# A change to a kernel

A Trainium2 kernel in raw Bass. Each change is traced through the code before it is run; then its result is given, and at the end why.

## The inputs

From the reference program:

~~~python
D_MODEL = 1024
BATCH = 1
SEQ = 1024
DEPTH = 1
DEC_BATCH = 8
DEC_SEQ = 4
PAST_LEN = 1024
PAGE_SIZE = 128
HEAD_DIM = 64
NSA_HEADS = 8
NSA_GROUPS = 2
NSA_HPG = NSA_HEADS // NSA_GROUPS
RET_HEADS = 4
RET_DK = 64
RET_DV = 64
MEM_HEADS = 4
N_MEM = 256
CMP_BLK = 32
CMP_STRIDE = 16
CMP_HID = 256
SLC_BLK = 64
N_SEL = 16
WINDOW = 512
Q_BLK = 128
RET_CHUNK = 128
N_EXPERTS = 32
TOP_K = 4
D_FF = 1024
SWIGLU_LIMIT = 7.0
SWIGLU_ALPHA = 1.702
MOE_BLK = 128
EPS = 1e-6
NEG = -1e30
BIG = 1e9
ROPE_BASE = 10000.0
SLC_RATIO = SLC_BLK // CMP_STRIDE
CMP_OVL = CMP_BLK // CMP_STRIDE - 1
NSA_Q_COLS = NSA_HEADS * HEAD_DIM
NSA_KV_COLS = 2 * NSA_GROUPS * HEAD_DIM
NSA_GATE_COLS = 3 * NSA_HEADS
RET_QK_COLS = RET_HEADS * RET_DK
RET_V_COLS = RET_HEADS * RET_DV
MEM_Q_COLS = MEM_HEADS * HEAD_DIM
SPLIT_SIZES = (NSA_Q_COLS, NSA_KV_COLS, NSA_KV_COLS, NSA_KV_COLS, NSA_GATE_COLS,
               RET_QK_COLS, RET_QK_COLS, RET_V_COLS, RET_V_COLS, MEM_Q_COLS)
~~~

The reference program's inputs, by name, type and shape:

~~~text
x_prompt: float32 [1, 1024, 1024]
x_sample: float32 [8, 4, 1024]
mem_prompt: float32 [1, 256, 1024]
cache_cmp_kv: float32 [1, 80, 128, 2, 2, 64]
cache_slc_kv: float32 [1, 80, 128, 2, 2, 64]
cache_win_kv: float32 [1, 8, 512, 2, 2, 64]
state_ret: float32 [1, 8, 4, 64, 64]
cache_mem_kv: float32 [1, 8, 256, 2, 4, 64]
page_table: int32 [8, 8]
norm1_g: float32 [1, 1024]
w_in: float32 [1, 1024, 2584]
q_norm_g: float32 [1, 64]
k_norm_cmp_g: float32 [1, 64]
k_norm_slc_g: float32 [1, 64]
k_norm_win_g: float32 [1, 64]
cmp_pe_k: float32 [1, 32, 64]
cmp_w1_k: float32 [1, 2048, 256]
cmp_w2_k: float32 [1, 256, 64]
cmp_pe_v: float32 [1, 32, 64]
cmp_w1_v: float32 [1, 2048, 256]
cmp_w2_v: float32 [1, 256, 64]
ret_norm_g: float32 [1, 64]
mem_norm_g: float32 [1, 1024]
w_mem_kv: float32 [1, 1024, 512]
mem_q_norm_g: float32 [1, 64]
mem_k_norm_g: float32 [1, 64]
w_out: float32 [1, 1024, 1024]
norm2_g: float32 [1, 1024]
w_router: float32 [1, 1024, 32]
b_router: float32 [1, 32]
w_up: float32 [1, 32, 1024, 2048]
b_up: float32 [1, 32, 2048]
w_down: float32 [1, 32, 1024, 1024]
b_down: float32 [1, 32, 1024]
~~~

## The kernel

This version passes the check below. Parts that the changes do not touch are left out, as marked.

~~~python
import concourse.bass as bass
from concourse import mybir
from contextlib import ExitStack
ALU = mybir.AluOpType
ACT = mybir.ActivationFunctionType
AX = mybir.AxisListType
F32 = mybir.dt.float32
BF16 = mybir.dt.bfloat16
I32 = mybir.dt.int32
P = 128
D = 1024
KC = D // P
S = 1024
PT = S // P
DB, QS = 8, 4
SR = DB * QS
T = S + SR
NT = PT + 1
HD = 64
G, HPG = 2, 4
# ... lines 21 to 23 left out
CQ, CKC, CKS, CKW, CGT, CRQ, CRK, CRV, CRG, CMQ = 0, 512, 768, 1024, 1280, 1304, 1560, 1816, 2072, 2328
EPS = 1e-6
NEG = -1e30
NCMP = 63
# ... lines 28 to 31 left out
NE, TOPK, FF = 32, 4, 1024
ALPHA, LIMIT = 1.702, 7.0
CAP = 176
WIDTHS = tuple(max(min(CAP, 180 - 4 * r), 168 - 2 * r, P) for r in range(NE))
NWIDE = sum(w > P for w in WIDTHS)
OB = 128
OB_MAX = -(-(T - P) // OB)
NOB = max(min((T * TOPK - n) // OB, n * OB_MAX) for n in range(1, NE + 1))
NG = -(-CAP // 32)
PAD = 32 * NG
TROWS = -(-(T + PAD) // 256) * 256
def shape_tables():
# ... lines 44 to 63 left out
    dn = p[None, None, :] - p[:, None, None]
# ... lines 65 to 75 left out
    for pair in range(2):
# ... lines 77 to 82 left out
    dn = a[None, :] - a[:, None]
    ds = np.zeros((P, 4, SR))
# ... lines 85 to 98 left out
    tok, gc = (p // 32) * QS + rq, (p % 32) // QS
# ... lines 100 to 108 left out
    at, packed = {}, []
# ... lines 110 to 119 left out
    tok = np.full((P, NT), T, np.int32)
# ... lines 121 to 128 left out
def rows(t):
    return SR if t == PT else P
def bc(ap, n):
    return ap.unsqueeze(2).broadcast_to([ap.shape[0], ap.shape[1], n])
def phase_project(nc, k):
    i, o, at, C = k.i, k.o, k.at, k.C
# ... lines 135 to 139 left out
    with ExitStack() as ctx:
        sb = lambda n, s, d=F32: ctx.enter_context(nc.sbuf_tensor(n, s, d))
        ps = lambda n, s, d=F32: ctx.enter_context(nc.psum_tensor(n, s, d))
        sem = k.sem
# ... lines 144 to 254 left out
        def _(pe):
            ident = C[:, at["ident"]]
# ... lines 257 to 421 left out
        def _(dve):
            n_dc = [0]
            def link(ins):
                n_dc[0] += 1
                ins.then_inc(s_dc, 1)
                dve.wait_ge(s_dc, n_dc[0])
# ... lines 428 to 440 left out
            def norm(t):
# ... lines 442 to 470 left out
                src = zz[:R, CRQ:CRQ + 512].rearrange("p (h x) -> p h x", x=32)
# ... lines 472 to 483 left out
            def retention(t):
# ... lines 485 to 488 left out
                for pair in range(2):
                    ins = nc.vector.scalar_tensor_tensor(out=Rst[:, pair, :], in0=Rst[:, pair, :],
# ... lines 491 to 508 left out
def phase_compress(nc, k):
    i, o, at, C, B = k.i, k.o, k.at, k.C, k.B
# ... lines 511 to 514 left out
    with ExitStack() as ctx:
        sb = lambda n, s, d=F32: ctx.enter_context(nc.sbuf_tensor(n, s, d))
        ps = lambda n, s, d=F32: ctx.enter_context(nc.psum_tensor(n, s, d))
        sem = k.sem
# ... lines 519 to 555 left out
        def load_pages(eng, gi, pool):
            b0, nb = SRC[gi]
            for b in range(nb):
                for pg in range(PAGES):
# ... lines 560 to 563 left out
                    src = i["cache_cmp_kv"][0, bass.ds(page, 1)].rearrange("o (m r) k g d -> (o m) r (k g) d", r=2)
                    h = 64 * (pg % 2)
                    dst = x2[h:h + 64, b, pg // 2].rearrange("p a (r d) -> p r a d", r=2)
# ... lines 567 to 621 left out
        def _(pe):
            ident = C[:, at["ident"]]
# ... lines 624 to 688 left out
            def link(ins):
                n_dc[0] += 1
                ins.then_inc(s_dc, 1)
                dve.wait_ge(s_dc, n_dc[0])
# ... lines 693 to 719 left out
def phase_prompt(nc, k):
    i, o, at, C, B = k.i, k.o, k.at, k.C, k.B
    wide = lambda x: UNITS[x][1] >= 4 and UNITS[x][0] in ("L", "W")
    win = lambda qt: list(range(max(0, qt - 4), qt + 1))
    UNITS = []
# ... lines 725 to 750 left out
    NPT, LAG = 4, 2
# ... lines 752 to 756 left out
    with ExitStack() as ctx:
        sb = lambda n, s, d=F32: ctx.enter_context(nc.sbuf_tensor(n, s, d))
        ps = lambda n, s, d=F32: ctx.enter_context(nc.psum_tensor(n, s, d))
        sem = k.sem
# ... lines 761 to 772 left out
        s_sc, s_nm, s_ex, s_p = sem("scores_done"), sem("neg_max_ready"), sem("exp_done"), sem("p_scaled")
        s_t, s_te = sem("p_transposed"), sem("pT_evicted")
        s_pv, s_o = sem("value_step_done"), sem("attn_out_copied")
        s_dc, s_out, s_z = sem("prompt_dve_chain"), sem("ret_state_stored"), sem("zero_ready")
# ... lines 777 to 782 left out
        def _(sp):
            sp.dma_start(o["ret_p"].rearrange("l b (i a) d e -> (l b a d) i e", a=2), k.Rst[:]).then_inc(s_out, 16)
            sp.dma_start(k.slot_dram.rearrange("e (r s) w -> (e r) (s w)", r=4), i["empty_slots"].rearrange("e (r s) w -> (e r) (s w)", r=4)).then_inc(s_out, 16)
            sp.wait_ge(s_z, 1)
            for rows_dram in (k.acc_dram, k.h_dram):
                sp.dma_start(rows_dram[T:T + PAD, :].rearrange("(b p) d -> p b d", p=PAD // 2),
                             zero[:PAD // 2].unsqueeze(1).broadcast_to([PAD // 2, 2, D])).then_inc(s_out, 16)
            sp.wait_ge(s_out, 64)
        @block.gpsimd
        def _(pool):
            nc.gpsimd.memset(zero[:], 0.0).then_inc(s_z, 1)
        @block.tensor
        def _(pe):
            ident = C[:, at["ident"]]
            def scores(x):
# ... lines 798 to 814 left out
                else:
                    kT, first = (k.ksT, 0) if kind == "L" else (k.kwT, win(qt)[0])
# ... lines 817 to 827 left out
                    else:
# ... lines 829 to 833 left out
                        for gg in range(G):
# ... lines 835 to 837 left out
                            if gg == 0:
                                mm.then_inc(s_sc, 1)
                mm.then_inc(s_sc, 1)
# ... lines 841 to 860 left out
            def values(y):
# ... lines 862 to 864 left out
                src = PTs[y % NPT]
# ... lines 866 to 899 left out
        def _(act):
            def exponentials(x):
# ... lines 902 to 909 left out
                if kind == "M":
                    if qt:
                        act.wait_ge(s_t, last_step[("M", qt - 1, 0)] + 1)
                    for h in range(4):
                        c0 = 512 * (h % 2) + 256 * (h // 2)
                        ins = nc.scalar.activation(Pm[:, h, :], t[:, c0:c0 + 256], ACT.Exp, bias=nm[:, r, h:h + 1],
                                                   accum_out=den[:, r, h:h + 1])
                    ins.then_inc(s_ex, 1)
# ... lines 918 to 922 left out
                for g in range(G):
                    if wide(x) and g:
                        act.wait_ge(s_nm, ex_by[x])
                    src = sc[g][:, 0:w] if wide(x) else t[:, 512 * g:512 * g + w]
                    ins = nc.scalar.activation(pbuf(qt, c)[:, g, b:b + w], src, ACT.Exp, bias=nm[:, r, g:g + 1],
                                               accum_out=den[:, r, g:g + 1])
                    if wide(x) or g:
                        ins.then_inc(s_ex, 1)
            def evict(y):
# ... lines 932 to 938 left out
                nc.scalar.copy(PTs[y % NPT][:w, 0:n], ptp[y % 2][:w, 0:n]).then_inc(s_te, 1)
            nc.scalar.activation(k.gate[:, 0:PT, :], k.gate[:, 0:PT, :], ACT.Sigmoid).then_inc(s_sg, 1)
            nc.scalar.activation(k.gate[:SR, PT, :], k.gate[:SR, PT, :], ACT.Sigmoid).then_inc(s_sg, 1)
# ... lines 942 to 949 left out
        def _(dve):
            n_dc = [0]
            def link(ins):
                n_dc[0] += 1
                ins.then_inc(s_dc, 1)
                dve.wait_ge(s_dc, n_dc[0])
            def maxima(x):
                kind, qt, c = UNITS[x]
                t, r = sc[x % 2], x % 4
                dve.wait_ge(s_sc, ex_by[x] - wide(x))
# ... lines 960 to 962 left out
                if kind == "C":
# ... lines 964 to 967 left out
                    ins = nc.vector.tensor_tensor(Pc[:], s3, bc(cst[:, 0, :], NCMP), ALU.add)
                elif kind == "M":
                    ins = red(nm[:, r, :].rearrange("p (i a) -> p a i", a=2), t[:].rearrange("p (a i n) -> p a i n", a=2, i=2))
                elif not wide(x):
                    ins = red(nm[:, r, 0:2], t[:].rearrange("p (g n) -> p g n", g=G)[:, :, 0:width(kind, qt)])
                else:
                    red(nm[:, r, 0:1], sc[0][:, 0:width(kind, qt)]).then_inc(s_nm, 1)
                    dve.wait_ge(s_sc, ex_by[x])
                    ins = red(nm[:, r, 1:2], sc[1][:, 0:width(kind, qt)])
                ins.then_inc(s_nm, 1)
            def scale(x):
# ... lines 979 to 981 left out
                if kind == "C":
# ... lines 983 to 989 left out
                    ins = nc.vector.tensor_tensor(Pc[:], Pc[:], bc(cst[:, 2, :], NCMP), ALU.mult)
                elif kind == "M":
                    link(nc.vector.reciprocal(rs[:, r, :], den[:, r, :]))
                    ins = nc.vector.tensor_tensor(Pm[:], Pm[:], bc(rs[:, r, :], 256), ALU.mult)
                else:
                    link(nc.vector.reciprocal(rs[:, r, 0:G], den[:, r, 0:G]))
                    w, b = width(kind, qt), base(kind)
                    for g in range(G):
                        p = pbuf(qt, c)[:, g, b:b + w]
                        gt = (g * HPG + c) * 3 + (1 if kind == "L" else 2)
                        ins = nc.vector.tensor_scalar(p, p, rs[:, r, g:g + 1], k.gate[:, qt, gt:gt + 1], ALU.mult, ALU.mult)
                ins.then_inc(s_p, 1)
# ... lines 1002 to 1011 left out
            nc.vector.tensor_copy(identb[:], C[:, at["ident"]])
# ... lines 1013 to 1017 left out
            nc.vector.tensor_copy(cmpb[:], B[:, at["cmpmask"]].rearrange("p (t n) -> p t n", t=PT)).then_inc(s_m, 1)
            dve.wait_ge(s_sg, 2)
            copied = 0
            for x in range(len(AT)):
                first = x < len(UNITS) and not wide(x)
# ... lines 1023 to 1035 left out
def load_caches(eng, k, st, pool):
    for b in range(DB // 2):
        bb = DB // 2 * st + b
        for pg in range(PAGES):
# ... lines 1040 to 1043 left out
            src = k.i["cache_slc_kv"][0, bass.ds(page, 1)].rearrange("o t k g d -> (o t) (k g d)")
            eng.dma_start(k.nat[:, b, pg, :], src).then_inc((k.s_cache, k.s_cache_pool)[pool][st], 16)
# ... lines 1046 to 1057 left out
def phase_sample(nc, k):
    i, o, at, C, B = k.i, k.o, k.at, k.C, k.B
    NB = DB // 2
    SL, NS, WN, NW, CM = 0, 1024, 1056, 1568, 1600
    with ExitStack() as ctx:
        sb = lambda n, s, d=F32: ctx.enter_context(nc.sbuf_tensor(n, s, d))
        ps = lambda n, s, d=F32: ctx.enter_context(nc.psum_tensor(n, s, d))
        sem = k.sem
# ... lines 1066 to 1082 left out
        s_z, s_q = sem("queries_zeroed"), sem("queries_spread")
# ... lines 1084 to 1106 left out
        def _(pe):
            ident = C[:, at["ident"]]
            def turn(st, r):
                for j in range(NTR[st]):
# ... lines 1111 to 1114 left out
                    for m in range(4):
                        if st == 2:
                            src = nat_m[r][:, m % 2, (m // 2) * P:(m // 2 + 1) * P]
                        else:
                            src = nat[:, r, 4 * j + m, 0:P] if j < 2 else natw[:, r, m, 0:P]
                        mm = nc.tensor.transpose(tp[n % 3][:, m, :], src, ident)
                    mm.then_inc(s_t, 1)
            def score(st, r):
# ... lines 1123 to 1126 left out
                first, last = r == 0, r == len(rows_of[st]) - 1
# ... lines 1128 to 1140 left out
            for st in range(3):
# ... lines 1142 to 1167 left out
                if st < 2:
# ... lines 1169 to 1176 left out
                    nc.tensor.transpose(tp[0][:NCMP, 2, :], Pr[:, CM:], ident).then_inc(s_pt, 1)
# ... lines 1178 to 1204 left out
        def evict_keys(eng, copy, st, r, e):
            for j in range(NTR[st]):
# ... lines 1207 to 1212 left out
                copy(kT[r % 2][:, 512 * j:512 * j + 512], tp[n % 3][:].rearrange("p a b -> p (a b)")).then_inc(s_te[e], 1)
# ... lines 1214 to 1231 left out
        def _(pool):
            nc.gpsimd.memset(Qz[:], 0.0)
            nc.gpsimd.memset(Qf[:], 0.0)
            nc.gpsimd.memset(k.qT[:, :, 512:1024], 0.0).then_inc(s_z, 1)
# ... lines 1236 to 1238 left out
        def _(dve):
            n_dc = [0]
            def link(ins):
                n_dc[0] += 1
                ins.then_inc(s_dc, 1)
                dve.wait_ge(s_dc, n_dc[0])
            nc.vector.memset(imp[:], 0.0)
            nc.vector.memset(pen[:], 0.0)
            dve.wait_ge(s_z, 1)
            for st in range(2):
                for g in range(G):
                    h = slice(64 * g, 64 * g + 64)
                    src = k.qT[h, :, S + 16 * st:S + 16 * st + 16].rearrange("p c (b q) -> p b c q", q=QS)
# ... lines 1252 to 1263 left out
            for st in range(3):
# ... lines 1265 to 1318 left out
                else:
# ... lines 1320 to 1326 left out
                    for a in range(2):
                        h = slice(64 * a, 64 * a + 64)
                        for m in range(2):
                            src = ob[h, m * P:m * P + P].rearrange("p (b h q) -> p b h q", h=4, q=QS)[:, :, 2 * m + a, :]
                            nc.vector.tensor_copy(k.mixT[h, 6 + m, S:T].rearrange("p (b q) -> p b q", q=QS), src)
def phase_retention_out(nc, k):
    i, o, at, C, B = k.i, k.o, k.at, k.C, k.B
    with ExitStack() as ctx:
        sb = lambda n, s, d=F32: ctx.enter_context(nc.sbuf_tensor(n, s, d))
        ps = lambda n, s, d=F32: ctx.enter_context(nc.psum_tensor(n, s, d))
        sem = k.sem
# ... lines 1338 to 1347 left out
        s_l, s_z, s_q, s_s, s_m, s_o, s_d = (sem("state_loaded"), sem("qxi_zeroed"), sem("qxi_spread"), sem("s_ret_scores"),
# ... lines 1349 to 1355 left out
        def _(sp):
            for m in range(2):
                sp.dma_start(st[:, m], dram_state(i["state_ret"])[:, m]).then_inc(s_l, 16)
            sp.dma_start(gain, i["ret_norm_g"].broadcast_to([P, HD])).then_inc(s_l, 16)
# ... lines 1360 to 1365 left out
        def _(pool):
            nc.gpsimd.memset(qx[:], 0.0).then_inc(s_z, 1)
            load_caches(pool, k, 0, True)
        @block.tensor
        def _(pe):
# ... lines 1371 to 1389 left out
            mm.then_inc(s_d, 1)
# ... lines 1391 to 1396 left out
                    mm = nc.tensor.transpose(tp[t % 2][:, m, :R], k.oret[:R, t, m * P:m * P + P], C[:R, at["ident"]][:, :R])
                mm.then_inc(s_t, 1)
        @block.scalar
        def _(act):
# ... lines 1401 to 1404 left out
            nc.scalar.activation(ms[:SR, 4 * PT:], ms[:SR, 4 * PT:], ACT.Sqrt).then_inc(s_rt, 1)
            for t in range(NT):
                act.wait_ge(s_t, t + 1)
                nc.scalar.copy(k.mixT[:, 4:6, t * P:t * P + rows(t)], tp[t % 2][:, 0:2, :rows(t)]).then_inc(s_e, 1)
        @block.vector
        def _(dve):
            n_dc = [0]
            def link(ins):
                n_dc[0] += 1
                ins.then_inc(s_dc, 1)
                dve.wait_ge(s_dc, n_dc[0])
            dve.wait_ge(s_z, 1)
            for r in range(DB):
                nc.vector.tensor_copy(qx[:, :, r, r * QS:(r + 1) * QS], k.rT[:, 2:4, r * QS:(r + 1) * QS])
            for h in range(4):
                last = nc.vector.tensor_tensor(vz[:, h], k.rvs[:, h * 64:h * 64 + 64].unsqueeze(1).broadcast_to([SR, DB, HD]),
# ... lines 1421 to 1431 left out
            dve.wait_ge(s_d, 1)
            for m in range(2):
                f = st[:, m].rearrange("p b e -> p (b e)")
                last = nc.vector.scalar_tensor_tensor(out=f, in0=f, scalar=C[:, at["decay"]][:, 2 + m:3 + m], in1=dR[m][:],
# ... lines 1436 to 1448 left out
            for R, ts, a, b in parts:
# ... lines 1450 to 1452 left out
                last = nc.vector.tensor_tensor(k.oret[:R, ts], k.oret[:R, ts], sg[:R, ts], ALU.mult)
            last.then_inc(s_f, 1)
def phase_out(nc, k):
    i, at, C, B = k.i, k.at, k.C, k.B
    with ExitStack() as ctx:
        sb = lambda n, s, d=F32: ctx.enter_context(nc.sbuf_tensor(n, s, d))
        ps = lambda n, s, d=F32: ctx.enter_context(nc.psum_tensor(n, s, d))
        sem = k.sem
# ... lines 1461 to 1468 left out
        ss = sb("ss_e", [P, 4 * NT])
        e64, ebase, ones = sb("e64", [P, NE]), sb("expert_base", [P, NE]), sb("ones_r", [P, P])
        hot, t1 = sb("onehot", [P, 2, TOPK, NE]), sb("rt1", [P, NE])
# ... lines 1472 to 1480 stand in the diff
        op = [[ps(f"eo{j}{n}", [P, 512]) for n in range(2)] for j in range(2)]
        tp = [ps(f"etp{j}", [P, 4, P]) for j in range(2)]
        rp, rk = ps("erp", [P, NE]), ps("rankp", [P, NE])
# ... lines 1484 to 1488 left out
        s_m, s_rk, s_e, s_ge, s_d, s_sc = (sem("chosen_ready"), sem("ranks_done"), sem("gate_diff"), sem("gate_exp_done"),
# ... lines 1490 to 1494 left out
        xsrc = lambda t: i["x_prompt"][0, t * P:(t + 1) * P, :] if t < PT else i["x_sample"].rearrange("b s d -> (b s) d")
# ... lines 1496 to 1500 left out
        def _(sp):
            def load_x(t):
                if t >= 2:
                    sp.wait_ge(s_x2, t - 1)
                sp.dma_start(x[t % 2][:rows(t), :], xsrc(t)).then_inc(s_x[t % 2], 16)
            load_x(0)
            load_x(1)
            sp.dma_start(g2, i["norm2_g"].broadcast_to([P, D])).then_inc(s_g, 16)
            sp.dma_start(br, i["b_router"].broadcast_to([P, NE])).then_inc(s_g, 16)
# ... lines 1510 to 1513 left out
            for t in range(NT):
# ... lines 1515 to 1517 left out
                R = rows(t)
# ... lines 1519 to 1521 left out
            first = sp.value_load(k.order[0:1, 0:1], min_val=0, max_val=NE - 1)
            wu = i["w_up"][0].rearrange("e (k p) (h q n) -> e p k h q n", p=P, h=2, q=2)
            for g in range(2):
                sp.dma_start(k.early[:, g], wu[bass.ds(first, 1), :, :, g, 0, :].rearrange("o p k n -> (o p) k n")).then_inc(s_u, 16)
            sp.wait_ge(s_st[0], 32 * 5)
# ... lines 1527 to 1540 stand in the diff
                R = rows(t)
                pe.wait_ge(s_h, t + 1)
                for j in range(2):
                    if t >= 1:
# ... lines 1545 to 1547 left out
                    for m in range(4):
                        c = 4 * j + m
                        mm = nc.tensor.transpose(tp[j][:, m, :R], h[t % 2][:R, c * P:c * P + P], C[:R, at["ident"]][:, :R])
# ... lines 1551 to 1557 left out
            def ranks(t):
                R = rows(t)
                pe.wait_ge(s_m, t + 1)
                if t >= 1:
                    pe.wait_ge(s_d, t)
                nc.tensor.matmul(rk[:R, :], ones[:, :R], before_me[:, t, :], start=True, stop=False)
                nc.tensor.matmul(rk[:R, :], B[:, at["before"]][:, :R], M[:, t, :], start=False, stop=True).then_inc(s_rk, 1)
# ... lines 1565 to 1578 left out
                        mm = nc.tensor.transpose(tp[m // 4][:, m % 4, :], braw[:, m, :], C[:, at["ident"]])
# ... lines 1580 to 1595 left out
        def _(act):
            def evict(t):
                R = rows(t)
                for j in range(2):
# ... lines 1600 to 1602 left out
                    nc.scalar.copy(hT[:, 4 * j:4 * j + 4, :R], tp[j][:, :, :R]).then_inc(s_te, 1)
            def gates(t):
                R = rows(t)
                act.wait_ge(s_e, t + 1)
                nc.scalar.activation(gd[:R, t % 2, :], gd[:R, t % 2, :], ACT.Exp, accum_out=gs[:R, t % 2:t % 2 + 1]).then_inc(s_ge, 1)
# ... lines 1608 to 1624 left out
        def _(dve):
            V = nc.vector
            n_dc = [0]
            def link(ins):
                n_dc[0] += 1
                ins.then_inc(s_dc, 1)
                dve.wait_ge(s_dc, n_dc[0])
            def rows_out(t):
# ... lines 1633 to 1637 left out
                for n in range(2):
                    half = xx[:R].rearrange("p (b y c j) -> p y c b j", b=4, y=2, c=4)[:, n]
                    last = V.tensor_tensor(half, blocks(op[t % 2][n][:R, :]), blocks(x[t % 2][:R, n * 512:n * 512 + 512]), ALU.add)
# ... lines 1641 to 1650 left out
            def choose(t):
# ... lines 1652 to 1656 left out
                for j in range(TOPK):
# ... lines 1658 to 1663 left out
                V.tensor_scalar(gd[:R, t % 2, :], v, v[:, 0:1], None, ALU.subtract).then_inc(s_e, 1)
                link(V.tensor_reduce(M[:R, t, :], hot[:R, t % 2].rearrange("p j e -> p e j"), AX.X, ALU.add))
                V.tensor_tensor(before_me[:, t + 1, :], before_me[:, t, :], M[:, t, :], ALU.add).then_inc(s_m, 1)
            def destinations(t):
                R = rows(t)
                dve.wait_ge(s_rk, t + 1)
# ... lines 1670 to 1685 stand in the diff
            for t in range(NT):
                rows_out(t)
                if t == 0:
                    dve.wait_ge(s_bt, 1)
                    V.tensor_copy(k.buT[:], tp[0][:].rearrange("p a b -> p (a b)"))
                    V.tensor_copy(k.bdT[:], tp[1][:, 0:2, :].rearrange("p a b -> p (a b)")).then_inc(s_bc, 1)
                    dve.wait_ge(s_bc, 1)
                    lin = k.buT[:].rearrange("p (e c) -> p e c", e=NE)[:, :, 8:16]
                    V.tensor_scalar(lin, lin, 1.0, None, ALU.add)
                if t >= 1:
# ... lines 1696 to 1703 stand in the diff
            V.scalar_tensor_tensor(out=k.key[:], in0=op[1][0][:, 0:NE], scalar=float(NE), in1=ex, op0=ALU.mult, op1=ALU.subtract)
            link(V.scalar_tensor_tensor(out=mine[:, 0:1], in0=op[1][0][:NE, NE:NE + 1], scalar=float(NE), in1=C[:NE, at["part"]],
                                        op0=ALU.mult, op1=ALU.subtract))
# ... lines 1707 to 1711 left out
def phase_experts(nc, k):
    i, at, C = k.i, k.at, k.C
    with ExitStack() as ctx:
        sb = lambda n, s, d=F32: ctx.enter_context(nc.sbuf_tensor(n, s, d))
        ps = lambda n, s, d=F32: ctx.enter_context(nc.psum_tensor(n, s, d))
        sem = k.sem
# ... lines 1718 to 1731 stand in the diff
        obf, osf = sb("obf", [P, NOB]), sb("osf", [P, NOB])
        obe, obs = sb("overflow_experts", [P, NOB + 1], I32), sb("overflow_starts", [P, NOB], I32)
        up = [ps(f"up{j}", [P, 2, 256]) for j in range(2)]
# ... lines 1735 to 1743 stand in the diff
                                               sem("y_rows_scaled"), sem("rows_added"))
        s_carry, s_dc = sem("wait_carrier"), sem("experts_dve_chain")
        s_l, s_nat, s_st = [sem(f"summed_loaded{t}") for t in range(NT)], [sem(f"rows_in_order_{n}") for n in ("dve", "act")], sem("outputs_stored")
        block = ctx.enter_context(nc.Block())
        h_quarters = k.h_dram.rearrange("r (b x) -> (r b) x", b=4)
        acc_quarters = k.acc_dram.rearrange("r (b x) -> (r b) x", b=4)
        slots = k.slot_dram.rearrange("e r w -> (e r) w")
        tiles = [t[:].rearrange("p a b n -> p (a b n)")[:, D * j:D * j + D] for t in (U[0], U[1], Dn) for j in range(8)]
        summed, natural = tiles[0:NT], tiles[NT:2 * NT]
        ORDER = [PT] + list(range(PT))
        stored = lambda ap: ap.rearrange("p (b c j) -> p c b j", b=4, c=KC)
# ... lines 1755 to 1762 stand in the diff
            eng.wait_ge(semaphore, value)
            if absorb and not isinstance(value, int):
                eng.sem_inc(s_carry, 1)
        def overflow(eng, body):
            eng.wait_ge(s_ov, 1)
            nblk = eng.value_load(obe[0:1, NOB:NOB + 1], min_val=0, max_val=NOB)
            with eng.If(nblk > 0):
                with eng.Fori(0, NOB) as b:
                    with eng.If(b < nblk):
                        body(b)
        def ordered_expert(eng, n):
            return eng.value_load(k.order[0:1, n:n + 1], min_val=0, max_val=NE - 1)
        def overflow_expert(eng, b):
            return eng.value_load(obe[0:1, bass.ds(b, 1)], min_val=0, max_val=NE - 1)
        @block.sync
        def _(sp):
            wu = i["w_up"][0].rearrange("e (k p) (h q n) -> e p k h q n", p=P, h=2, q=2)
            wd = i["w_down"][0].rearrange("e (q k p) n -> e p q k n", p=P, q=2)
            def load(n, e):
                pick = lambda ap: ap[bass.ds(e, 1)].rearrange("o p k n -> (o p) k n")
                for q in range(2):
# ... lines 1784 to 1789 stand in the diff
                    need(sp, s_dn, 8 * n)
                    sp.dma_start(Dn[:, q], pick(wd[:, :, q, :, :])).then_inc(s_wd[q], 16)
            for n in range(NE):
# ... lines 1793 to 1801 stand in the diff
            for t in ORDER:
                sp.dma_start(summed[t][:rows(t)], k.acc_dram[t * P:t * P + rows(t), :]).then_inc(s_l[t], 16)
            sp.wait_ge(s_st, 16 * NT)
        @block.gpsimd
        def _(pool):
            at_rows = lambda ap: bass.IndirectOffsetOnAxis(ap=ap, axis=0)
# ... lines 1808 to 1836 stand in the diff
        @block.tensor
        def _(pe):
            def expert(n, N):
                need(pe, s_hT, groups(n + 1))
                for c in range(8):
                    if c == 0 and isinstance(n, int) and n == 0:
                        pe.wait_ge(k.s_u0, 32)
                    elif c % 4 == 0:
                        need(pe, s_u[c // 4], 32 * n + (32 if c else 0))
                    need(pe, s_ln, n * 8 + max(c - 1, 0))
                    for h in range(2):
                        w0 = (c % 4) * P
                        for kk in range(KC):
                            mm = nc.tensor.matmul(up[c % 2][:, h, :N], U[c // 4][:, h, kk, w0:w0 + P], hT[:, kk, :N],
                                                  start=(kk == 0), stop=(kk == KC - 1))
                    mm.then_inc(s_up, 1)
                for d in range(8):
                    if d == 0:
                        need(pe, s_wd[0], n * 16 + 16)
                        need(pe, s_wd[1], n * 16 + 16)
                    need(pe, s_yT, n * 8 + max(d - 1, 0))
                    for kk in range(KC):
                        if d == 0:
                            need(pe, s_a, n * 8 + kk + 1)
# ... lines 1861 to 1866 stand in the diff
        @block.scalar
        def _(act):
            def scaled(n, gate, ng):
# ... lines 1870 to 1903 stand in the diff
                scaled(b + NE, lambda a: spread_o[:, 1, a:a + 1], 4)
            overflow(act, block_body)
            for m, t in enumerate(ORDER):
                R = rows(t)
                dst = k.o["xp"][0, t * P:t * P + P, :] if t < PT else k.o["xs"].rearrange("b s d -> (b s) d")
                if m % 2 == 1:
                    act.wait_ge(s_l[t], 16)
                    nc.scalar.copy(in_order(natural[t][:R]), stored(summed[t][:R])).then_inc(s_nat[1], 1)
                act.wait_ge(s_nat[m % 2], m // 2 + 1)
                act.dma_start(dst, natural[t][:R]).then_inc(s_st, 16)
        @block.vector
        def _(dve):
            V = nc.vector
            n_dc = [0]
            def link(ins):
                n_dc[0] += 1
# ... lines 1920 to 1935 stand in the diff
                    need(dve, s_up, n * 8 + c + 1)
                    V.tensor_scalar(gl[:, b, :N], up[b][:, 0, :N], bu[:, c:c + 1], LIMIT, ALU.add, ALU.min).then_inc(s_gl, 1)
                    V.tensor_scalar(ln[:, b, :N], up[b][:, 1, :N], bu[:, 8 + c:9 + c], 1.0 - LIMIT, ALU.add, ALU.max).then_inc(s_ln, 1)
                    need(dve, s_sg, n * 8 + c + 1)
                    V.tensor_tensor(gm[:, b, :N], gl[:, b, :N], sg[:, b, :N], ALU.mult).then_inc(s_gm, 1)
                    need(dve, s_gm, n * 8 + c + 1)
                    V.scalar_tensor_tensor(out=aT[:, c, :N], in0=ln[:, b, :N], scalar=1.0 + LIMIT, in1=gm[:, b, :N],
                                           op0=ALU.min, op1=ALU.mult).then_inc(s_a, 1)
                    if behind is not None and c == 1:
                        give_y(behind, groups_of[behind])
            def overflow_list():
# ... lines 1947 to 1968 left out
                link(V.tensor_tensor(ob[:], ex.unsqueeze(1).broadcast_to([P, NOB, NE]), bc(obf[:], NE), ALU.is_equal))
                link(V.tensor_tensor(ob[:], ob[:], st[:].unsqueeze(1).broadcast_to([P, NOB, NE]), ALU.mult))
                link(V.tensor_reduce(osf[:], ob[:], AX.X, ALU.add))
                link(V.scalar_tensor_tensor(out=osf[:], in0=C[:, at["blk"]], scalar=float(OB), in1=osf[:], op0=ALU.mult, op1=ALU.add))
                V.tensor_scalar(obs[:], osf[:], float(NE * TROWS - OB), None, ALU.min).then_inc(s_ov, 1)
            def columns_of(n_is, mine, rows_in, columns, everywhere, index):
                for w in range(2):
                    ins = V.transpose(columns[:, w, :], rows_in[:, :, w])
                ins.then_inc(s_is, 1)
                need(dve, s_is, n_is + 1, absorb=mine)
                for q in range(4):
                    ins = V.tensor_copy(everywhere[32 * q:32 * q + 32], columns[:])
# ... lines 1981 to 2013 stand in the diff
                if m % 2 == 0:
                    R = rows(t)
                    dve.wait_ge(s_l[t], 16)
                    V.tensor_copy(in_order(natural[t][:R]), stored(summed[t][:R])).then_inc(s_nat[0], 1)
def program(nc, i, o, at):
    k = Ctx()
    k.i, k.o = i, o
    with ExitStack() as ctx:
        taken = []
        def sem(name):
            taken.append(nc.alloc_semaphore(name))
            return taken[-1]
# ... lines 2026 to 2029 left out
        k.sem = sem
        k.at = {n: slice(a, a + w) for n, (a, w) in at.items()}
        dram = lambda n, s, d=F32: nc.dram_tensor(n, s, d, kind="Internal").ap()
        k.h_dram, k.acc_dram = dram("h_rows", (T + PAD, D)), dram("summed_rows", (T + PAD, D))
        k.slot_dram = dram("slot_tokens_gates", (NE, TROWS, 2))
        sb = lambda n, s, d=F32: ctx.enter_context(nc.sbuf_tensor(n, s, d))
        k.C = sb("tables_sb", [P, i["tables_a"].shape[1]])
        k.tok = sb("tokens_sb", [P, NT], I32)
        k.logits = sb("logits", [P, 6, NE])
        k.cnt, k.key, k.order = sb("expert_rows", [P, NE]), sb("size_key", [P, NE]), sb("expert_order", [P, NE], I32)
        k.buT, k.bdT = sb("b_up_T", [P, NE * 16]), sb("b_down_T", [P, NE * 8])
        k.early = sb("w_up0", [P, 2, KC, 512])
        with ExitStack() as att:
# ... lines 2043 to 2049 left out
            k.gate = sb("gate", [P, NT, 24])
# ... lines 2051 to 2066 left out
            with ExitStack() as dec:
                k.nat = dec.enter_context(nc.sbuf_tensor("cache_rows", [P, DB // 2, PAGES, 256], F32))
                k.natw = dec.enter_context(nc.sbuf_tensor("window_rows", [P, DB // 2, 4, 256], F32))
# ... lines 2070 to 2093 left out
    (tables_a, tables_b), at, tokens, slots = shape_tables()
# ... lines 2095 to 2107 left out
~~~

## The check

Each version is built for the chip and then run in the instruction-level simulator with its race detector on. The run must end, and the outputs must be finite and agree with the reference within bounds. A version can fail by a data race, a semaphore race, a deadlock, NaN or inf, wrong values, a read of memory that it has not written, or a refusal by the build. The simulator fills memory that was never written with NaN and refuses most reads of bytes that still belong to an earlier tile.

## Change 1, to the kernel above

~~~diff
--- before.py
+++ after.py
@@ -1472,9 +1472,9 @@
         M, before_me = sb("chosen", [P, NT, NE]), k.qT[:, 2, 0:(NT + 1) * NE].rearrange("p (t e) -> p t e", t=NT + 1)
         tv, ti = sb("topv", [P, 2, TOPK]), sb("topi", [P, 1])
         gd, gs = sb("gate_exp", [P, 2, TOPK]), sb("gate_sum", [P, 2])
-        pair = sb("token_gate", [P, NT, TOPK, 2])
+        pair = sb("token_gate", [P, PT, TOPK, 2])
         slot, hd, df = sb("slot", [P, NE]), sb("slot_hot", [P, TOPK, NE]), sb("destf", [P, TOPK])
-        dest = sb("dest", [P, NT, TOPK], I32)
+        dest, pair_s, dest_s = sb("dest", [P, PT, TOPK], I32), sb("token_gate_s", [P, 2]), sb("dest_s", [P, 1], I32)
         mine, bigger, hot32, number = sb("own_key", [NE, 2]), sb("bigger", [NE, NE]), sb("place_hot", [NE, NE]), sb("expert_number", [NE, P])
         free = k.natw[:].rearrange("p b m x -> p (b m x)")
         x = [free[:, D * j:D * j + D] for j in range(2)]
@@ -1527,14 +1527,16 @@
             sp.wait_ge(s_st[1], 32 * 4)
         @block.gpsimd
         def _(pool):
-            for t in range(NT):
-                R = rows(t)
+            table = k.slot_dram.rearrange("e r w -> (e r) w")
+            for t in range(PT):
                 pool.wait_ge(s_d, t + 1)
                 for j in range(TOPK):
-                    nc.gpsimd.indirect_dma_start(out=k.slot_dram.rearrange("e r w -> (e r) w"),
-                                                 out_offset=bass.IndirectOffsetOnAxis(ap=dest[:R, t, j:j + 1], axis=0),
-                                                 in_=pair[:R, t, j, :], in_offset=None).then_inc(s_sc, 16)
-            pool.wait_ge(s_sc, 16 * NT * TOPK)
+                    nc.gpsimd.indirect_dma_start(out=table, out_offset=bass.IndirectOffsetOnAxis(ap=dest[:, t, j:j + 1], axis=0),
+                                                 in_=pair[:, t, j, :], in_offset=None).then_inc(s_sc, 16)
+            pool.wait_ge(s_d, NT)
+            nc.gpsimd.indirect_dma_start(out=table, out_offset=bass.IndirectOffsetOnAxis(ap=dest_s[:], axis=0),
+                                         in_=pair_s[:], in_offset=None).then_inc(s_sc, 16)
+            pool.wait_ge(s_sc, 16 * (PT * TOPK + 1))
         @block.tensor
         def _(pe):
             def router(t):
@@ -1670,16 +1672,28 @@
                 link(V.tensor_tensor(slot[:R], rk[:R, :], ebase[:R], ALU.add))
                 link(V.tensor_tensor(hd[:R], hot[:R, t % 2], slot[:R].unsqueeze(1).broadcast_to([R, TOPK, NE]), ALU.mult))
                 link(V.tensor_reduce(df[:R], hd[:R], AX.X, ALU.add))
-                V.tensor_copy(dest[:R, t, :], df[:R])
+                if t < PT:
+                    V.tensor_copy(dest[:, t, :], df[:])
+                else:
+                    for j in range(TOPK):
+                        V.tensor_copy(dest_s[SR * j:SR * j + SR], df[:SR, j:j + 1])
                 dve.wait_ge(s_ge, t + 1)
                 link(V.reciprocal(gs[:R, t % 2:t % 2 + 1], gs[:R, t % 2:t % 2 + 1]))
-                V.tensor_scalar(pair[:R, t, :, 1], gd[:R, t % 2, :], gs[:R, t % 2:t % 2 + 1], None, ALU.mult).then_inc(s_d, 1)
+                if t < PT:
+                    ins = V.tensor_scalar(pair[:, t, :, 1], gd[:, t % 2, :], gs[:, t % 2:t % 2 + 1], None, ALU.mult)
+                else:
+                    for j in range(TOPK):
+                        ins = V.tensor_scalar(pair_s[SR * j:SR * j + SR, 1:2], gd[:SR, t % 2, j:j + 1], gs[:SR, t % 2:t % 2 + 1],
+                                              None, ALU.mult)
+                ins.then_inc(s_d, 1)
             ex = C[:, at["expert"]]
             V.memset(before_me, 0.0)
             V.memset(M[:], 0.0)
             V.memset(ones[:], 1.0)
             V.tensor_scalar(ebase[:], ex, float(TROWS), None, ALU.mult)
-            V.tensor_copy(pair[:, :, :, 0], bc(k.tok[:], TOPK))
+            V.tensor_copy(pair[:, :, :, 0], bc(k.tok[:, 0:PT], TOPK))
+            for j in range(TOPK):
+                V.tensor_copy(pair_s[SR * j:SR * j + SR, 0:1], k.tok[:SR, PT:NT])
             V.tensor_copy(number[:], C[:NE, at["part"]].broadcast_to([NE, P]))
             V.tensor_scalar(e64[:], ex, -64.0, None, ALU.add).then_inc(s_one, 1)
             dve.wait_ge(s_one, 1)
@@ -1696,8 +1710,8 @@
                     choose(t - 1)
                 if t >= 2:
                     destinations(t - 2)
+            destinations(NT - 2)
             choose(NT - 1)
-            destinations(NT - 2)
             destinations(NT - 1)
             dve.wait_ge(s_ct, 1)
             V.tensor_copy(k.cnt[:], op[1][0][:, 0:NE])
@@ -1718,14 +1732,13 @@
         U = [k.early, sb("w_up1", [P, 2, KC, 512])]
         Dn = sb("w_down", [P, 2, 4, D])
         got, turned = sb("slot_rows", [P, 2, 32, 2]), sb("slot_columns", [P, 2, 2, 32])
-        spread, idx = sb("slot_columns4", [P, 4, 2, 2, 32]), sb("row_index", [P, 4, 2, 32], I32)
-        got_f, turned_f = sb("slot_rows_f", [32, 32, 2]), sb("slot_columns_f", [32, 2, 32])
-        spread_f, idx_f = sb("slot_columns4_f", [P, 2, 32]), sb("row_index_f", [P, 32], I32)
+        rep, idx, gate = sb("quadrant_rows", [P, 4, P]), sb("row_index", [P, 8 * NE], I32), sb("gate_columns", [P, 8 * NE])
+        idx_n, gate_n, bu_n = sb("row_index_cur", [P, 4, 8], I32), sb("gates_cur", [P, 2, 8]), sb("b_up_cur", [P, 4, 16])
         got_o, turned_o = sb("slot_rows_o", [32, 32, 2]), sb("slot_columns_o", [32, 2, 32])
         spread_o, idx_o = sb("slot_columns4_o", [P, 2, 32]), sb("row_index_o", [P, 32], I32)
         xg, ysb = sb("x_rows", [P, NG, 256]), sb("y_rows", [P, NG, 256])
         hT, aT, yT = sb("hT", [P, KC, PAD]), sb("actT", [P, KC, CAP]), sb("yT", [P, KC, PAD])
-        bu, bd = sb("b_up_cur", [P, 16]), sb("b_down_cur", [P, 8])
+        bu_o, bd = sb("b_up_cur_o", [P, 16]), sb("b_down_cur", [P, 8])
         gl, ln, sg, gm = (sb("glu", [P, 2, CAP]), sb("lin", [P, 2, CAP]), sb("sig", [P, 2, CAP]), sb("glusig", [P, 2, CAP]))
         ones, nb, inc, st = sb("ones_e", [P, NE]), sb("nb", [P, NE]), sb("inc", [P, NE]), sb("start", [P, NE])
         over, cap, ob = sb("over", [P, NE]), sb("capacity", [P, NE]), sb("obt", [P, NOB, NE])
@@ -1735,9 +1748,10 @@
         dn = [ps(f"down{j}", [P, 512]) for j in range(2)]
         s_u = [sem(f"up_piece_loaded{q}") for q in range(2)]
         s_wd = [sem(f"down_piece_loaded{q}") for q in range(2)]
-        s_il, s_io, s_is, s_ix = [sem(f"slots_loaded{q}") for q in range(2)], sem("block_slots_loaded"), sem("slots_spread"), sem("row_index_ready")
+        s_il, s_io, s_is, s_ix = sem("slots_loaded"), sem("block_slots_loaded"), sem("slots_spread"), sem("row_index_ready")
+        s_tu, s_rp, s_gc, s_gn = sem("slots_turned"), sem("slots_replicated"), sem("gate_columns_ready"), sem("gates_cur_ready")
         s_z, s_ov = sem("buffers_zeroed"), sem("overflow_listed")
-        s_xg, s_hT = sem("rows_gathered"), sem("rowsT_ready")
+        s_xg, s_hT = [sem(f"rows_gathered{a}") for a in range(NG)], sem("rowsT_ready")
         s_bu, s_up, s_gl, s_ln, s_sg, s_gm, s_a = (sem("b_up_ready"), sem("up_done"), sem("glu_ready"), sem("lin_ready"),
                                                    sem("sigmoid_ready"), sem("glusig_ready"), sem("act_ready"))
         s_bd, s_dn, s_yT, s_yr, s_ys, s_acc = (sem("b_down_ready"), sem("down_done"), sem("yT_ready"), sem("y_rows_ready"),
@@ -1755,8 +1769,7 @@
         in_order = lambda ap: ap.rearrange("p (c b j) -> p c b j", b=4, c=KC)
         groups_of = [-(-n // 32) for n in WIDTHS]
         groups = lambda n: sum(groups_of[:n]) if isinstance(n, int) else 4 * n + (sum(groups_of) - 4 * NE)
-        at_place = lambda first, all_, *of: (lambda n: (lambda a: first[(slice(None), *of, slice(8 * n + a, 8 * n + a + 1))] if n < 2 else
-                                                        all_[(slice(None), n // 8, n // 4 % 2, *of, slice(8 * (n % 4) + a, 8 * (n % 4) + a + 1))]))
+        gathers = lambda a, n: sum(g > a for g in groups_of[:n]) if isinstance(n, int) else n + (sum(g > a for g in groups_of) - NE)
         def need(eng, semaphore, value, absorb=False):
             if isinstance(value, int) and value <= 0:
                 return
@@ -1784,6 +1797,9 @@
                     if isinstance(n, int) and n == 0 and q == 0:
                         continue
                     need(sp, s_up, 8 * n + 4 * q - 4)
+                    if isinstance(n, int) and n == 0:
+                        for a in range(groups_of[0]):
+                            sp.wait_ge(s_xg[a], 16)
                     for h in range(2):
                         sp.dma_start(U[q][:, h], pick(wu[:, :, :, h, q, :])).then_inc(s_u[q], 16)
                 for q in range(2):
@@ -1793,9 +1809,10 @@
                 load(n, ordered_expert(sp, n))
             def body(b):
                 start = sp.value_load(obs[0:1, bass.ds(b, 1)], min_val=0, max_val=NE * TROWS - OB)
-                need(sp, s_ix, b + 2, absorb=True)
+                need(sp, s_ix, b + NE, absorb=True)
                 sp.dma_start(got_o[0:4], slots[bass.ds(start, OB), :].rearrange("(a i) w -> a i w", i=32)).then_inc(s_io, 16)
                 load(b + NE, overflow_expert(sp, b))
+            sp.wait_ge(s_z, 1)
             overflow(sp, body)
             nblk = sp.value_load(obe[0:1, NOB:NOB + 1], min_val=0, max_val=NOB)
             need(sp, s_acc, nblk * 64 + 16 * groups(NE), absorb=True)
@@ -1808,29 +1825,27 @@
             def gather(n, index, ng):
                 need(pool, s_hT, groups(n), absorb=True)
                 for a in range(ng):
-                    nc.gpsimd.indirect_dma_start(out=xg[:, a, :], out_offset=None, in_=h_quarters, in_offset=at_rows(index(a))).then_inc(s_xg, 16)
+                    nc.gpsimd.indirect_dma_start(out=xg[:, a, :], out_offset=None, in_=h_quarters, in_offset=at_rows(index(a))).then_inc(s_xg[a], 16)
             def add_rows(n, index, ng):
                 need(pool, s_acc, groups(n) * 16, absorb=True)
                 for a in range(ng):
                     need(pool, s_ys, groups(n) + a + 1, absorb=True)
                     nc.gpsimd.indirect_dma_start(out=acc_quarters, out_offset=at_rows(index(a)), in_=ysb[:, a, :], in_offset=None,
                                                  compute_op=ALU.add).then_inc(s_acc, 16)
-            placed = at_place(idx_f, idx)
-            nc.gpsimd.memset(got_f[:], 0.0).then_inc(s_z, 1)
-            nc.gpsimd.memset(got[:], 0.0).then_inc(s_z, 1)
-            pool.wait_ge(s_ix, 1)
-            gather(0, placed(0), groups_of[0])
+            placed = lambda n: (lambda a: idx_n[:, n % 4, a:a + 1])
             nc.gpsimd.memset(yT[:], 0.0)
             nc.gpsimd.memset(got_o[:], 0.0).then_inc(s_z, 1)
-            gather(1, placed(1), groups_of[1])
-            pool.wait_ge(s_ix, 2)
+            for n in range(2):
+                pool.wait_ge(s_ix, n + 1)
+                gather(n, placed(n), groups_of[n])
             for n in range(NE):
                 add_rows(n, placed(n), groups_of[n])
                 if n + 2 < NE:
+                    pool.wait_ge(s_ix, n + 3)
                     gather(n + 2, placed(n + 2), groups_of[n + 2])
             def body(b):
                 index = lambda a: idx_o[:, a:a + 1]
-                need(pool, s_ix, b + 3, absorb=True)
+                need(pool, s_ix, b + NE + 1, absorb=True)
                 gather(b + NE, index, 4)
                 add_rows(b + NE, index, 4)
             overflow(pool, body)
@@ -1861,6 +1876,12 @@
                         mm = nc.tensor.matmul(dn[d % 2][:, :N], Dn[:, kk // 4, kk % 4, d * P:d * P + P], aT[:, kk, :N],
                                               start=(kk == 0), stop=(kk == KC - 1))
                     mm.then_inc(s_dn, 1)
+            pe.wait_ge(s_tu, 1)
+            for q in range(4):
+                mm = nc.tensor.matmul(dn[0][:].rearrange("p (w h q j) -> p q h w j", w=2, h=2, q=4)[:, q], rep[:, q, :], turned[:],
+                                      start=(q == 0), stop=(q == 3))
+            mm.then_inc(s_rp, 1)
+            pe.wait_ge(s_gc, 1)
             for n in range(NE):
                 expert(n, WIDTHS[n])
             overflow(pe, lambda b: expert(b + NE, OB))
@@ -1870,34 +1891,31 @@
                 for a in range(ng):
                     need(act, s_yr, groups(n) + a + 1)
                     nc.scalar.activation(ysb[:, a, :], ysb[:, a, :], ACT.Copy, scale=gate(a)).then_inc(s_ys, 1)
-            placed = at_place(spread_f, spread, 1)
+            placed = lambda n: (lambda a: gate_n[:, n % 2, a:a + 1])
             def body(n, N, e, behind=None):
                 need(act, s_yT, n * 8)
+                if isinstance(n, int):
+                    nc.scalar.copy(gate_n[:, n % 2], gate[:, bass.ds(e * 8, 8)]).then_inc(s_gn, 1)
                 nc.scalar.copy(bd[:], k.bdT[:, bass.ds(e * 8, 8)]).then_inc(s_bd, 1)
                 for c in range(8):
                     need(act, s_gl, n * 8 + c + 1)
                     nc.scalar.activation(sg[:, c % 2, :N], gl[:, c % 2, :N], ACT.Sigmoid, scale=ALPHA).then_inc(s_sg, 1)
                     if behind is not None and c == 2:
+                        act.wait_ge(s_gn, behind + 1)
                         scaled(behind, placed(behind), groups_of[behind])
                 need(act, s_bd, n + 1)
                 need(act, s_yr, groups(n), absorb=True)
                 for d in range(8):
                     need(act, s_dn, n * 8 + d + 1)
                     nc.scalar.activation(yT[:, d, :N], dn[d % 2][:, :N], ACT.Identity, bias=bd[:, d:d + 1]).then_inc(s_yT, 1)
-            def load_slots(n, dst, semaphore):
-                e = ordered_expert(act, n)
-                src = k.slot_dram[bass.ds(e, 1), 0:256, :].rearrange("o (a i) w -> (o a) i w", i=32)
-                act.dma_start(dst, src).then_inc(semaphore, 16)
-            act.wait_ge(s_z, 1)
-            for n in range(2):
-                load_slots(n, got_f[8 * n:8 * n + 8], s_il[0])
-            act.wait_ge(s_z, 2)
-            for n in range(2, NE):
-                p0 = 32 * (n // 8) + 8 * (n % 4)
-                load_slots(n, got[p0:p0 + 8, n // 4 % 2], s_il[1])
-            act.wait_ge(s_z, 3)
+            for h in range(2):
+                act.dma_start(got[:, h], k.slot_dram[16 * h:16 * h + 16, 0:256, :].rearrange("e (a i) w -> e a (i w)", i=32)).then_inc(s_il, 16)
+            act.wait_ge(s_ix, 1)
+            nc.scalar.copy(gate[:], dn[0][:, 8 * NE:16 * NE]).then_inc(s_gc, 1)
+            act.wait_ge(s_gc, 1)
             for n in range(NE):
                 body(n, WIDTHS[n], ordered_expert(act, n), n - 1 if n else None)
+            act.wait_ge(s_gn, NE)
             scaled(NE - 1, placed(NE - 1), groups_of[NE - 1])
             def block_body(b):
                 body(b + NE, OB, overflow_expert(act, b))
@@ -1920,16 +1938,21 @@
                 ins.then_inc(s_dc, 1)
                 dve.wait_ge(s_dc, n_dc[0])
             def take_x(n, ng):
-                need(dve, s_xg, 16 * groups(n + 1), absorb=True)
                 for a in range(ng):
+                    need(dve, s_xg[a], 16 * gathers(a, n + 1), absorb=True)
                     V.transpose(hT[:, :, 32 * a:32 * a + 32], xg[:, a, :].rearrange("p (c j) -> p c j", c=KC)).then_inc(s_hT, 1)
             def give_y(n, ng):
                 need(dve, s_yT, n * 8 + 8, absorb=True)
                 need(dve, s_acc, groups(n) * 16, absorb=True)
                 for a in range(ng):
                     V.transpose(ysb[:, a, :].rearrange("p (c j) -> p c j", c=KC), yT[:, :, 32 * a:32 * a + 32]).then_inc(s_yr, 1)
-            def body(n, N, e, behind=None):
-                V.tensor_copy(bu[:], k.buT[:, bass.ds(e * 16, 16)]).then_inc(s_bu, 1)
+            def prepare(n):
+                e = ordered_expert(dve, n)
+                if n >= 4:
+                    dve.wait_ge(s_acc, 16 * groups(n - 3))
+                V.tensor_copy(idx_n[:, n % 4], idx[:, bass.ds(e * 8, 8)]).then_inc(s_ix, 1)
+                V.tensor_copy(bu_n[:, n % 4], k.buT[:, bass.ds(e * 16, 16)]).then_inc(s_bu, 1)
+            def body(n, N, bu, behind=None):
                 need(dve, s_bu, n + 1)
                 for c in range(8):
                     b = c % 2
@@ -1981,33 +2004,33 @@
                 ins.then_inc(s_is, 1)
                 need(dve, s_is, n_is + 2, absorb=mine)
                 V.tensor_scalar(index[:], everywhere[:, 0], 4.0, C[:, at["quarter"]], ALU.mult, ALU.add).then_inc(s_ix, 1)
-            dve.wait_ge(s_il[0], 32)
-            columns_of(0, False, got_f, turned_f, spread_f, idx_f)
-            take_x(0, groups_of[0])
-            body(0, WIDTHS[0], ordered_expert(dve, 0))
-            dve.wait_ge(s_il[1], 16 * (NE - 2))
+            for q in range(4):
+                V.tensor_copy(rep[:, q, :].rearrange("p (b j) -> p b j", b=4),
+                              C[:, at["ident"]][:, 32 * q:32 * q + 32].unsqueeze(1).broadcast_to([P, 4, 32]))
+            dve.wait_ge(s_il, 32)
             for h in range(2):
                 for w in range(2):
                     ins = V.transpose(turned[:, h, w, :], got[:, h, :, w])
-            link(ins)
-            for q in range(4):
-                for b in range(4):
-                    ins = V.tensor_copy(spread[32 * b:32 * b + 32, q], turned[32 * q:32 * q + 32])
-            link(ins)
-            for q in range(4):
-                ins = V.tensor_scalar(idx[:, q], spread[:, q, :, 0], 4.0, C[:, at["quarter"]], ALU.mult, ALU.add)
-            ins.then_inc(s_ix, 1)
+            ins.then_inc(s_tu, 1)
+            dve.wait_ge(s_rp, 1)
+            link(V.tensor_scalar(idx[:], dn[0][:, 0:8 * NE], 4.0, C[:, at["quarter"]], ALU.mult, ALU.add))
+            for n in range(2):
+                prepare(n)
             overflow_list()
-            for n in range(1, NE):
+            for n in range(NE):
                 take_x(n, groups_of[n])
-                body(n, WIDTHS[n], ordered_expert(dve, n), n - 1)
+                if n + 2 < NE:
+                    prepare(n + 2)
+                body(n, WIDTHS[n], bu_n[:, n % 4], n - 1 if n else None)
             give_y(NE - 1, groups_of[NE - 1])
             def block_body(b):
                 need(dve, s_io, 16 + b * 16, absorb=True)
                 need(dve, s_acc, groups(b + NE) * 16, absorb=True)
-                columns_of(2 * b + 2, True, got_o, turned_o, spread_o, idx_o)
+                columns_of(2 * b, True, got_o, turned_o, spread_o, idx_o)
                 take_x(b + NE, 4)
-                body(b + NE, OB, overflow_expert(dve, b))
+                e = overflow_expert(dve, b)
+                V.tensor_copy(bu_o[:], k.buT[:, bass.ds(e * 16, 16)]).then_inc(s_bu, 1)
+                body(b + NE, OB, bu_o)
                 give_y(b + NE, 4)
             overflow(dve, block_body)
             for m, t in enumerate(ORDER):
~~~

### Trace

1. Inventory of the diff.
 - phase_out tiles: `pair`, `dest` shrink to PT tiles; new `pair_s` [128,2], `dest_s` [128,1].
 - phase_out pool: 8*4 scatters plus one of 128 offsets; final wait 16*33.
 - phase_out vector: sample rows go to partitions 32j; `destinations(NT - 2)` moves ahead of `choose(NT - 1)`.
 - phase_experts tiles: `rep`, `idx`, `gate`, rings `idx_n`, `gate_n`, `bu_n`; `bu_o`; the first-slot tiles go.
 - Semaphores: `s_il` single, `s_tu/s_rp/s_gc/s_gn` new, `s_xg` one per group.
 - sync: waits on `s_xg` before U[1]; `s_ix` offset now NE; `s_z` wait before overflow.
 - pool: both memsets first, then gathers per `s_ix`.
 - tensor: four replicating matmuls into dn[0].
 - scalar: two slot loads, `gate` copy, `gate_n` ring; all `s_z` waits gone.
 - vector: `prepare`, new preamble and loop.

2. Sample scatter. `dest_s[SR * j:SR * j + SR]` for j=0..3 covers partitions 0..127, and so do both columns of `pair_s`. `df` and the reciprocal are linked; `s_d` rises on the last of the four multiplies, and pool waits `s_d` 9. Column 0 comes from `k.tok[:SR, PT:NT]`. Increments are 32+1 DMAs, 528 in all, matching `16 * (PT * TOPK + 1)`. Each token uses four distinct experts, and tokens of one expert differ in their rank `rk`, so offsets do not repeat.

3. Does the reorder starve anything? `destinations(7)` needs `s_rk` 8: ranks(7) waits `s_m` 8 (choose(7), in the loop at t=8) and `s_d` 7 (destinations(6), same trip). It reads hot[1] and gd[1]; choose(8) writes index 0, last read by destinations(6). The printed waits form no cycle; the PE calling loop is left out.

4. Slot load. TROWS = 1280, so `e` and `a` cannot merge; source is [16,8,64], destination `got[:, h]` [128,32,2]. Both hold 8192 elements in the same order: partition 8(e%16)+a, then 64 words. Would the builder refuse unequal dims? The Trainium skill's DMA page takes each side's slowest dim separately when it chooses the engine count, so the hardware form likely allows it. A builder shape check is not shown, and this remains a small risk. All of `got` is written, so the dropped memset is not missed.

5. Replication arithmetic. Transposing gives turned[32q+i,h,w,j] = slot i, group j%8, expert 16h+4q+j//8. `rep[p,q,m]` is ident[p,32q+m%32], so the product copies row 32q+m%32 to partition m. Output column is 256w+128h+32q+j = 256w+8e+a. That agrees with `dn[0][:, 0:8 * NE]` for indices and the upper half for gates. Shapes are [128,2,2,32] on both sides, 128 moving columns.

6. Accumulation flags: only q=0 has start, with one bank and disjoint columns. The skill's PSUM page gives exactly this idiom: the first clears the bank's bits, later matmuls find them clear and overwrite. Stale data is therefore not added.

7. Bank dn[0] between engines. PE to vector: `s_rp`. The vector read is linked before prepare(0) raises `s_ix`; scalar waits `s_ix` 1 before its copy, so the two readers do not overlap. PE waits `s_gc` before any expert. All three handovers are closed.

8. Ring `idx_n`, four deep. prepare(0), (1) run first; iteration n prepares n+2. At n=2, prepare(4) waits `s_acc` 16*groups(1)=96: adds of expert 0 finished, slot 0 free. Is there a cycle? For general n it needs adds through n-2, whose scaling ran inside iteration n-1; pool issues them before gather(n), which take_x(n) has already awaited. gather(n) itself waits `s_ix` n+1, raised in iteration n-2. At n=29, prepare(31) waits groups(28), adds 0..27. No cycle appears.

9. Split `s_xg`. groups_of[0] = 6 (width 176). take_x(1), a=5 waits 16*2. gather(1) needs `s_hT` 6, after every group of expert 0 was consumed, so two increments of one `s_xg[a]` are never in flight together. In blocks gathers(a, b+33) = b+1+32 for a<4. Sync's early wait on 16 depends only on pool, vector, PE and scalar, none of which waits for U[1] first.

10. `gate_n` and `bu_n`. Body n writes gate_n[n%2]; scaled(n-2) read it during body n-1, ahead of the `s_yT` increments that body n waits for first. scaled(n-1) waits `s_gn` n, the last waits 32. `s_bu` reaches n+1 through prepare(n), and blocks continue from 33. `columns_of(2 * b, ...)` matches `s_is` now starting at zero; `s_ix` is 32 before block 0, and sync's b+32 and pool's b+33 fit.

11. The removed `s_z` waits. `got_o` is covered by `sp.wait_ge(s_z, 1)`. yT is different: pool's `memset(yT[:], 0.0)` carries no increment of its own and scalar no longer waits on `s_z`. Is the memset ordered before scalar's first yT write, and before give_y reads columns 176..191? The remaining chain is memset, second memset, pool waits `s_ix`, gather, `s_xg`, take_x, `s_hT`, matmuls, `s_dn`, scalar. The only unsignalled link is pool program order between the memsets and the gather.

12. Correction to any easy closing there: the skill's GPSIMD page says queue order is no barrier between the Q7 cores, so that link is not completion order in the strict sense. In time, the memsets start at phase entry, while expert 0's down outputs follow two slot DMAs, replication, gathers and a full up-projection. The written values would be right; whether the detector counts pool order into a DMA as ordering cannot be read here.

13. Space: tiles removed come to 3968+64 bytes per partition and added ones to 4608, growth 576. The total cannot be formed.

14. Weighing: indices, counts and ring reuse close, with no certain failure. The riskiest new access is scalar's yT write after the lost `s_z` wait; it rests on pool issuing `gather(n, placed(n), groups_of[n])` behind the memsets. A data race there is the likeliest failure, ahead of a shape refusal on the slot load. The forecast leans to a pass.

Verdict before the run: it passes the check (chance of passing: 68 in 100).

### Result

The version failed with a data race.

~~~text
RaceCondition: Single-core race (core 0)
WRITE(yT) without proper synchronization with prior op WRITE(yT) which is Pool instruction #154, but this WRITE is only synchronized with Pool instructions through #153.
Prior Instruction I-12943 :  PL Memset out=[dt.float32@yT_set:[[1536, 128], [1, 1536]]] mode=Const constant=0 
Current Instruction I-21589 : ACT Activation wait:S[down_done]>=1 out=[dt.float32@yT_set:[[1536, 128], [1, 176]]] in=[dt.float32@down0_set:[[512, 128], [1, 176]], dt.float32@b_down_cur_set:[[8, 128], [1, 1]], 1, 0] func=ActivationFunctionType.Identity  update:S[yT_ready]++1
~~~

## Trying a fix

Step 11 found this fault. Pool #154 is its memset of `yT`; the scalar Activation that waits on `down_done` >= 1 is ordered only through #153. One scalar wait on `s_z`, raised by the following `got_o` memset, must precede its first `yT` write.

~~~diff
--- before.py
+++ after.py
@@ -1914,4 +1914,5 @@
             nc.scalar.copy(gate[:], dn[0][:, 8 * NE:16 * NE]).then_inc(s_gc, 1)
             act.wait_ge(s_gc, 1)
+            act.wait_ge(s_z, 1)
             for n in range(NE):
                 body(n, WIDTHS[n], ordered_expert(act, n), n - 1 if n else None)
~~~

`s_z` rises once, on the Pool memset behind the one of `yT`, so the wait covers both and precedes every scalar write of `yT`. The vector reads in `give_y` inherit the order through `s_yT`. Neither memset waits for anything in this phase, so no cycle arises, and sync's own wait for 1 is unaffected. No space is added. The remaining risk is a second fault in the new rings or in the overflow path, hidden by this one. Chance of passing: 83 in 100.

The patched version passed the check.

The pass confirms that the wait on `s_z` closes the race on `yT`, and that no second fault stood behind it in this check; the patched version was not run on a chip. The patch cures the fault and leaves the change's new slot load, replication and rings intact. Scalar also waits for the `got_o` memset, which it does not itself need.

## Why change 1 failed

The rule that decides the case is the race detector's; the Trainium skill's GPSIMD page only points to it. Completion gates what waits on an instruction's own semaphore and does not hold back the next Pool instruction; and to the detector the increment of a gather issued later does not report the end of an earlier memset for which Pool had neither waited nor drained. Before the change, `act.wait_ge(s_z, 3)` carried that report to scalar.

In the detector's view the order is missing. The memset starts far earlier than the first down output, so harm on a chip is improbable.

The trace in hindsight. Step 11 found the right pair, but step 12 left it open with "whether the detector counts pool order into a DMA as ordering cannot be read here", and step 14 leaned to a pass. The detector's rule is indeed not printed, but the page on GPSIMD that step 12 itself cites pointed to the answer no. The check judges order, so the argument from elapsed time and "The written values would be right" was no substitute for a wait.

The recounted figures hold: 528 scatter increments, 96 for `prepare(4)`, 576 bytes of growth. Step 4's doubt about the shapes had no consequence: the failing version was built and ran as far as the first down output, and the patched version passed.

To carry over. When a change removes a wait that reported a Pool memset's completion, on its own semaphore or on that of a later Pool memset, look for another such wait before each other engine touches the buffer. The semaphore of a later Pool-issued DMA is not one unless Pool itself waited for the memset, directly or through other engines, or drained, before it issued that DMA.
